# A change to a kernel

A Trainium2 kernel in raw Bass. Each change is traced through the code before it is run; then its result is given, and at the end why.

## The inputs

From the reference program:

~~~python
D_MODEL = 1024
BATCH = 1
SEQ = 256
DEPTH = 1
CHUNK = 64
N_LEFT_CHUNKS = 8
BAND = (N_LEFT_CHUNKS + 1) * CHUNK
ATT_HEADS = 8
HEAD_DIM = 64
ATT_WIDTH = ATT_HEADS * HEAD_DIM
MAX_REL = 128
SGU_BLOCK = 128
SGU_GROUPS = 8
SGU_WIDTH = 512
SGU_GROUP_DIM = SGU_WIDTH // SGU_GROUPS
IN_WIDTH = 3 * ATT_WIDTH + 2 * SGU_WIDTH
N_BRANCHES = 2
N_EXPERTS = 32
TOP_K = 4
D_EXPERT = D_MODEL
SWIGLU_LIMIT = 7.0
SWIGLU_ALPHA = 1.702
EXPERT_BLOCK = 256
N_MOD = 6
EPS = 1e-6
kernel_name = "hybrid_chunk_attn_gmlp_moe_block"
_drawn_inputs = setup_inputs
def setup_inputs(seed: int = 0) -> dict:
    key = jax.random.key(seed)
    ks = jax.random.split(key, 26)
    L, D = DEPTH, D_MODEL
    def nrm(k, shape, scale):
        return jax.random.normal(k, shape, jnp.float32) * scale
    return {
        "x": nrm(ks[0], (BATCH, SEQ, D), 1.0),
        "c": nrm(ks[1], (BATCH, D), 1.0),
        "w_ada": nrm(ks[2], (L, D, N_MOD * D), D ** -0.5),
        "b_ada": nrm(ks[3], (L, N_MOD * D), 0.02),
        "g_pre_mix": 1.0 + nrm(ks[4], (L, D), 0.05),
        "g_post_mix": 1.0 + nrm(ks[5], (L, D), 0.05),
        "w_in": nrm(ks[6], (L, D, IN_WIDTH), D ** -0.5),
        "rel_bias": nrm(ks[7], (L, ATT_HEADS, 2 * MAX_REL + 1), 0.5),
        "sgu_ln_g": 1.0 + nrm(ks[8], (L, SGU_WIDTH), 0.05),
        "sgu_ln_b": nrm(ks[9], (L, SGU_WIDTH), 0.02),
        "w_spatial": nrm(ks[10], (L, SGU_GROUPS, SGU_BLOCK, SGU_BLOCK), 0.5 * SGU_BLOCK ** -0.5),
        "b_spatial": 1.0 + nrm(ks[11], (L, SGU_GROUPS, SGU_BLOCK), 0.1),
        "w_branch_a": nrm(ks[12], (L, ATT_WIDTH, D), ATT_WIDTH ** -0.5),
        "w_branch_b": nrm(ks[13], (L, SGU_WIDTH, D), SGU_WIDTH ** -0.5),
        "w_gate": nrm(ks[14], (L, D, N_BRANCHES * D), D ** -0.5),
        "b_gate": nrm(ks[15], (L, N_BRANCHES * D), 0.02),
        "w_out": nrm(ks[16], (L, D, D), D ** -0.5),
        "g_pre_ffn": 1.0 + nrm(ks[17], (L, D), 0.05),
        "g_post_ffn": 1.0 + nrm(ks[18], (L, D), 0.05),
        "w_router": nrm(ks[19], (L, D, N_EXPERTS), D ** -0.5),
        "b_router": nrm(ks[20], (L, N_EXPERTS), 0.01),
        "w_gate_up": nrm(ks[21], (L, N_EXPERTS, D, 2 * D_EXPERT), D ** -0.5),
        "b_gate_up": nrm(ks[22], (L, N_EXPERTS, 2 * D_EXPERT), 0.02),
        "w_down": nrm(ks[23], (L, N_EXPERTS, D_EXPERT, D), D_EXPERT ** -0.5),
        "b_down": nrm(ks[24], (L, N_EXPERTS, D), 0.02),
    }
def setup_inputs(seed=0):
    import zlib
    import numpy as np
    out = dict(_drawn_inputs(seed))
    spreads = {}
    factors = {'b_gate': 4.127, 'b_gate_up': 6.096, 'b_down': 8.0, 'sgu_ln_g': 3.2, 'sgu_ln_b': 3.494}
    for name, (base, spread) in spreads.items():
        noise = np.random.default_rng([zlib.crc32(name.encode()), seed]).standard_normal(out[name].shape)
        drawn = base * np.exp(spread * noise) if base else spread * noise
        out[name] = __import__('jax').numpy.asarray(drawn.astype(out[name].dtype))
    for name, factor in factors.items():
        out[name] = (out[name] * factor).astype(out[name].dtype)
    return out
~~~

## The kernel

This version passes the check below. Parts that the changes do not touch are left out, as marked.

~~~python
from contextlib import ExitStack
import concourse.bass as bass
from concourse import mybir
ALU = mybir.AluOpType
ACT = mybir.ActivationFunctionType
F32 = mybir.dt.float32
I32 = mybir.dt.int32
BF16 = mybir.dt.bfloat16
AX = mybir.AxisListType
P = 128
TOK, D = 256, 1024
TT = TOK // P
KD = D // P
AW = 512
KA = AW // P
HEADS, HD = 8, 64
NREL = 257
GROUPS = 8
NMOD = 6
NEXP, TOPK = 32, 4
F = 1024
TB = 64
NARROW = 32
NBLK = TOK // TB
BR = 256
NBR = F // BR
LIMIT, ALPHA, EPS = 7.0, 1.702, 1e-6
NEG = -1e30
BW = 3 * P
PAGE = 4096
RING = 5
PAGES = [("dve", "ada", 0, 0), ("dve", "ada", 0, 1), ("dve", "ada", 1, 0), ("dve", "ada", 1, 1)]
# ... lines 33 to 36 left out
IN_COL = {"q": 0, "k": AW, "v": 2 * AW, "u": 3 * AW, "vv": 4 * AW}
def page_of(name, part=0, half=0):
    return [n for n, pg in enumerate(PAGES) if pg[1:] == (name, part, half)][0]
def consumed(n):
    who, name, i, _ = PAGES[n]
    if who == "dve":
        return "dve_page", sum(1 for pg in PAGES[:n + 1] if pg[0] == "dve")
    if name in ("ba", "bb"):
        return "branch", KD
    if name == "wo":
        return "wo", TT
    return "proj", 4 + 2 * sum(1 for pg in PAGES[:n + 1] if pg[0] == "pe") + (0 if name == "q" else 2)
def block_program(nc, x, c, w_ada, b_ada, g_pre_mix, g_post_mix, w_in, rel_rev, sgu_ln_g, sgu_ln_b,
                  w_spatial, b_spatial, w_branch_a, w_branch_b, w_gate, b_gate, w_out, g_pre_ffn,
                  g_post_ffn, w_router, b_router, w_gate_up, b_gate_up, w_down, b_down, out):
    with ExitStack() as ctx:
        def sb(name, shape, dt=F32):
            return ctx.enter_context(nc.sbuf_tensor(name, shape, dt))
        def psum(name, shape):
            return ctx.enter_context(nc.psum_tensor(name, shape, F32))
        def sem(name):
            return ctx.enter_context(nc.semaphore(name))
        arena = sb("arena", [P, 11 * PAGE])
        def page(n, cols=PAGE):
            return arena[:, n * PAGE:n * PAGE + cols]
        def part(start, cols):
            return arena[:, start:start + cols]
# ... lines 64 to 95 left out
        gain2 = sb("gain2", [P, D])
        ident = sb("ident", [P, P])
        ones = sb("ones", [P, P])
        iota = sb("iota", [P, TOK])
        rank = sb("rank", [P, TT, NEXP])
        gate_tab = sb("gate_tab", [P, TT, NEXP])
        nblk_i = sb("nblk_i", [P, NEXP], I32)
        wide_i = sb("wide_i", [P, NEXP], I32)
        bgu = sb("bgu", [32 + NBR, 2, BR])
        pick = sb("pick", [32 + NBR, NBR, TB])
        work = sb("work", [P, 3200])
        prob = work[:, 0:2 * BW].rearrange("p (b k) -> p b k", b=2)
        probT = work[:, 768:768 + BW]
        ln_g = work[:, 1152:1152 + AW]
        ln_b = work[:, 1664:1664 + AW]
        wr = work[:, 2176:2176 + KD * NEXP].rearrange("p (k e) -> p k e", k=KD)
        before = work[:, 2432:2432 + P]
        brow = work[0:HEADS, 0:BW]
        sel = work[:, 0:128].rearrange("p (t j) -> p t j", t=TT)
        selg = work[:, 128:384].rearrange("p (t c j) -> p t c j", t=TT, c=2)
        hgT = work[:, 384:896]
        actT = work[:, 384:896]
        selgT = work[:, 896:1152].rearrange("p (t n) -> p t n", t=TT)
        y_sb = work[:, 1152:1664]
        hg = work[:, 1664:2176]
        glu = work[:, 1664:2176].rearrange("p (h n) -> p h n", h=2)
        lin = work[:, 2176:2688].rearrange("p (h n) -> p h n", h=2)
        sig = work[:, 2688:3200].rearrange("p (h n) -> p h n", h=2)
        bd_rows = work[0:NEXP, 1152:1152 + D]
        gateT = work[0:NEXP, 2560:2560 + TOK].rearrange("p (t n) -> p t n", t=TT)
        chosen = work[:, 0:64].rearrange("p (t e) -> p t e", t=TT)
        expo = work[:, 64:128].rearrange("p (t e) -> p t e", t=TT)
        over = work[:, 128:384].rearrange("p (e m) -> p e m", m=8)
        nblk_f = work[:, 384:448].rearrange("p (w e) -> p w e", w=2)
        upto = work[:, 448:512].rearrange("p (t e) -> p t e", t=TT)
        small = sb("small", [P, 352])
        c_act = small[:, 0:8]
        c_sig = small[:, 8:16]
        cb_col = small[:, 16:40]
        c_col = small[:, 16:24]
        bg_col = small[:, 24:40]
        ssq = small[:, 40:52]
# ... lines 138 to 152 left out
        UP, TOKS, TURN = (0, 1), 2, 3
        pp = psum("pp", [P, 4, 512])
        po = psum("po", [P, 4, 512])
        bias_rows = nc.dram_tensor("bias_rows", [HEADS, P, BW], F32)
        x1_dram = nc.dram_tensor("x1_dram", [P, TT, D], F32)
# ... lines 158 to 167 left out
        s_wsm = sem("s_wsm")
        s_ssx, s_scale, s_h = sem("s_ssx"), sem("s_scale"), sem("s_h")
        s_proj, s_projev = sem("s_proj"), sem("s_projev")
        s_mv, s_lnsq, s_lnn, s_lng, s_lnd = sem("s_mv"), sem("s_lnsq"), sem("s_lnn"), sem("s_lng"), sem("s_lnd")
        s_sgu, s_yb = sem("s_sgu"), sem("s_yb")
        s_score, s_soft, s_exp, s_prob = sem("s_score"), sem("s_soft"), sem("s_exp"), sem("s_prob")
        s_pT, s_pTev, s_pv, s_ya = sem("s_pT"), sem("s_pTev"), sem("s_pv"), sem("s_ya")
        s_br, s_mg, s_merged = sem("s_br"), sem("s_mg"), sem("s_merged")
        s_wo, s_sqh, s_ug, s_ssy = sem("s_wo"), sem("s_sqh"), sem("s_ug"), sem("s_ssy")
        s_x1, s_ssx1, s_h2 = sem("s_x1"), sem("s_ssx1"), sem("s_h2")
        s_spill, s_h2p, s_h2T, s_lg, s_ngm, s_ex = (sem("s_spill"), sem("s_h2p"), sem("s_h2T"), sem("s_lg"),
                                                    sem("s_ngm"), sem("s_ex"))
        s_chosen, s_rank, s_tabs, s_gT, s_gTev = (sem("s_chosen"), sem("s_rank"), sem("s_tabs"), sem("s_gT"),
                                                  sem("s_gTev"))
        s_gates, s_bd, s_open = sem("s_gates"), sem("s_bd"), sem("s_open")
        s_dve = sem("s_dve")
        s_act = sem("s_act")
        s_gup = [[sem(f"s_gup{b}{i}") for i in range(4)] for b in range(2)]
        s_bgu = [sem(f"s_bgu{b}") for b in range(2)]
        s_dlo = [sem(f"s_dlo{b}") for b in range(2)]
        s_dhi = sem("s_dhi")
        s_sel, s_hg, s_hgs, s_turn, s_turned = sem("s_sel"), sem("s_hg"), sem("s_hgs"), sem("s_turn"), sem("s_turned")
        s_selT, s_selTev = sem("s_selT"), sem("s_selTev")
        s_gu, s_glu, s_lin, s_sig = sem("s_gu"), sem("s_glu"), sem("s_lin"), sem("s_sig")
        s_tmp, s_actv, s_aT, s_aTev = sem("s_tmp"), sem("s_actv"), sem("s_aT"), sem("s_aTev")
        s_y, s_ysb, s_yrow = sem("s_y"), sem("s_ysb"), sem("s_yrow")
        s_fin, s_sqf, s_uf, s_ssf = sem("s_fin"), sem("s_sqf"), sem("s_uf"), sem("s_ssf")
        s_x1b, s_yo, s_out = sem("s_x1b"), sem("s_yo"), sem("s_out")
# ... lines 196 to 206 left out
        def page_src(n):
            _, name, i, half = PAGES[n]
            if name == "ada":
                return ada_v[:, 4 * half:4 * half + 4, i * D:(i + 1) * D]
            if name == "gate":
                return gate_v[:, :, i * 512:(i + 1) * 512]
            if name == "wo":
                return wo_v[:, 4 * i:4 * i + 4, :]
            if name in ("ba", "bb"):
                return {"ba": ba_v, "bb": bb_v}[name]
            return in_v[:, :, IN_COL[name]:IN_COL[name] + AW]
        def page_k(n, k):
            cols = D if PAGES[n][1] in ("ada", "wo", "ba", "bb") else AW
            return page(n % RING)[:, k * cols:(k + 1) * cols]
        def page_landed(eng, n):
            eng.wait_ge(s_page[n % RING], 16 * (n // RING + 1))
        def page_free(eng, n):
            signal, count = consumed(n)
            eng.wait_ge({"dve_page": s_dve_page, "branch": s_br, "wo": s_wo, "proj": s_proj}[signal], count)
        block = ctx.enter_context(nc.Block())
        @block.sync
        def _(sp):
            def small_loads(n):
                if n == 0:
                    sp.dma_start(cb_rows[0:KD, :], c.rearrange("a (k p) -> (a k) p", p=P)).then_inc(s_c, 16)
                    sp.dma_start(cb_rows[KD:3 * KD, :], b_gate.rearrange("a (k p) -> (a k) p", p=P)).then_inc(s_c, 16)
                    sp.dma_start(bm, b_ada.rearrange("a (n d) -> (a n) d", d=D)).then_inc(s_bm, 16)
                if n == 2:
                    sp.dma_start(x_sb, x_v).then_inc(s_x, 16)
                if n == 3:
                    sp.dma_start(scale, g_pre_mix[0:1, :].to_broadcast([P, D])).then_inc(s_gain[0], 16)
                if n == 5:
                    sp.dma_start(ws, w_spatial[0].rearrange("g t s -> t g s")).then_inc(s_ws, 16)
                    sp.dma_start(brow[:, P - 1:BW], rel_rev[0]).then_inc(s_brow, 16)
                    sp.dma_start(gain1, g_post_mix[0:1, :].to_broadcast([P, D])).then_inc(s_gain[1], 16)
                if n == 7:
                    sp.dma_start(gain2[:], g_post_ffn[0:1, :].to_broadcast([P, D])).then_inc(s_gain[3], 16)
                    sp.dma_start(ln_g, sgu_ln_g[0:1, :].to_broadcast([P, AW])).then_inc(s_ln, 16)
                    sp.dma_start(ln_b, sgu_ln_b[0:1, :].to_broadcast([P, AW])).then_inc(s_ln, 16)
                    sp.dma_start(wr, w_router[0].rearrange("(k p) e -> p k e", p=P)).then_inc(s_wr, 16)
                    sp.dma_start(b_rt, b_router[0:1, :].to_broadcast([P, NEXP])).then_inc(s_wr, 16)
                    for r in range(2):
                        sp.dma_start(bsb[HD * r:HD * r + HD, :, :],
                                     bs_v[r:r + 1].to_broadcast([HD, KA, P])).then_inc(s_bs, 16)
            bs_v = b_spatial[0].rearrange("(m r) t -> r m t", r=2)
            def load_bgu(slot, e):
                sp.dma_start(bgu[32 * slot:32 * slot + NBR, :, :], bgu_v[e]).then_inc(s_bgu[slot], 16)
            def load_gu(slot, e, i):
                sp.dma_start(gu_w[slot][:, 2 * i:2 * i + 2, :, :].rearrange("p k s f -> p k (s f)"),
                             gu_v[e, :, 2 * i:2 * i + 2, :]).then_inc(s_gup[slot][i], 16)
            for n in range(len(PAGES)):
                small_loads(n)
                if n == page_of("gate", 3):
                    sp.wait_ge(s_sgu, KA // 2)
                    load_gu(1, 1, 1)
                if n == page_of("wo", 0):
                    sp.wait_ge(s_lnd, TT)
                    sp.dma_start(bd_rows, b_down[0]).then_inc(s_bd, 16)
                if n >= RING:
                    page_free(sp, n - RING)
                src = page_src(n)
                sp.dma_start(page(n % RING).rearrange("p (k n) -> p k n", k=src.shape[1]),
                             src).then_inc(s_page[n % RING], 16)
            def load_dlo(slot, e):
                sp.dma_start(dlo_w[slot], dn_v[e, :, 0:4, :]).then_inc(s_dlo[slot], 16)
            def load_dhi(e):
                sp.dma_start(dhi_w, dn_v[e, :, 4:8, :]).then_inc(s_dhi, 16)
            load_bgu(0, 0)
            load_bgu(1, 1)
            page_free(sp, page_of("gate", 3))
            load_gu(0, 0, 0)
            sp.wait_ge(s_pv, HEADS)
            load_gu(1, 1, 2)
            page_free(sp, page_of("ba"))
            for slot, i in ((0, 1), (0, 2), (1, 3)):
                load_gu(slot, slot, i)
            page_free(sp, page_of("wo", 1))
            load_gu(0, 0, 3)
            load_gu(1, 1, 0)
            sp.wait_ge(s_spill, 16 * TT)
            sp.wait_ge(s_h2, TT)
            load_dlo(0, 0)
            load_dhi(0)
            sp.wait_ge(s_lg, TT)
            load_dlo(1, 1)
            sp.wait_ge(s_tabs, 1)
            done = sp.alloc_register("sp_blocks")
            sp.reg_mov(done, 0)
            def count_blocks(e):
                nb = sp.value_load(nblk_i[0:1, bass.ds(e, 1)], min_val=1, max_val=NBLK)
                sp.reg_add(done, done, nb)
                return sp.snap(done, min_val=1, max_val=NEXP * NBLK)
            total = count_blocks(0)
            sp.wait_ge(s_y, total)
            load_dhi(1)
            with sp.Fori(0, NEXP // 2 - 1) as i:
                for slot in range(2):
                    e = i * 2 + (2 + slot)
                    total = sp.snap(done, min_val=1, max_val=NEXP * NBLK)
                    sp.wait_ge(s_gu, total * 2)
                    load_bgu(slot, e)
                    for q in range(4):
                        load_gu(slot, e, q)
                    sp.wait_ge(s_y, total)
                    load_dlo(slot, e)
                    total = count_blocks(i * 2 + (1 + slot))
                    sp.wait_ge(s_y, total)
                    load_dhi(e)
            sp.dma_start(x1_back, x1_dram[:, :, :]).then_inc(s_x1b, 16)
            for t in range(TT):
                sp.wait_ge(s_yo, t + 1)
                sp.dma_start(out_v[:, t, :], y_out[:, t, :]).then_inc(s_out, 16)
            sp.wait_ge(s_out, 16 * TT)
        @block.gpsimd
        def _(pool):
            g = nc.gpsimd
            g.memset(ident[:], 0.0).then_inc(s_pool, 1)
            g.memset(ones[:], 1.0).then_inc(s_pool, 1)
            g.memset(eps_col, EPS).then_inc(s_pool, 1)
            pool.wait_ge(s_pool, 3)
            g.affine_select(out=ident[:], in_=ident[:], compare_op=ALU.not_equal, fill=1.0, base=0,
                            pattern=[[-1, P]], channel_multiplier=1).then_inc(s_const, 1)
            g.affine_select(out=before, in_=ones[:], compare_op=ALU.is_gt, fill=0.0, base=0,
                            pattern=[[1, P]], channel_multiplier=-1).then_inc(s_const, 1)
            g.iota(iota[:], pattern=[[1, TOK]], base=0, channel_multiplier=0,
                   allow_small_or_imprecise_dtypes=True).then_inc(s_const, 1)
            for slot in range(2):
                pool.wait_ge(s_const, 3 + slot)
                rows = slice(32 * slot, 32 * slot + NBR)
                g.tensor_copy(pick[rows, :, :], ident[rows, rows].rearrange("r (i a) -> r i a", a=1).to_broadcast(
                    [NBR, NBR, TB])).then_inc(s_const, 1)
            pool.wait_ge(s_brow, 16)
            g.tensor_copy(brow[:, 0:P - 1], brow[:, P - 1:P].to_broadcast([HEADS, P - 1])).then_inc(s_bfill, 1)
# ... lines 340 to 352 left out
            for t in range(TT):
# ... lines 354 to 356 left out
                pool.wait_ge(s_lng, t + 1)
                g.tensor_tensor(vv[:, t, :], vv[:, t, :], ln_b, ALU.add).then_inc(s_lnd, 1)
            for m in range(KD):
                pool.wait_ge(s_mg, m + 1)
# ... lines 361 to 367 left out
        def _(act):
# ... lines 369 to 377 left out
            act.wait_ge(s_adasum, 1)
            a.copy(shift, po[:, 2:4, :].rearrange("p b n -> p (b n)")).then_inc(s_mod_a, 1)
            bank = 0
            def evac(dst, func, n_banks=1, **kw):
                nonlocal bank
                act.wait_ge(s_proj, bank + 1)
                a.activation(dst, pp[:, bank % 4, :], func, **kw).then_inc(s_projev, 1)
                bank += 1
            def heads(buf, b):
                return buf[:, 2 * b:2 * b + 2, :].rearrange("p m t -> p (m t)")
# ... lines 388 to 402 left out
            act.wait_ge(s_h, TT)
            a.copy(shift, po[:, 0:2, :].rearrange("p b n -> p (b n)")).then_inc(s_mod_a, 1)
            for t in range(TT):
                evac(vv[:, t, :], ACT.Gelu)
# ... lines 407 to 410 left out
            def softmax_exp(h):
                act.wait_ge(s_soft, h + 1)
                a.activation(prob[:, h % 2, 0:P], prob[:, h % 2, 0:P], ACT.Exp, bias=nmax[:, h % 2, 0:1],
                             accum_out=psm[:, h % 2, 0:1])
                a.activation(prob[:, h % 2, P:BW], prob[:, h % 2, P:BW], ACT.Exp, bias=nmax[:, h % 2, 1:2],
                             accum_out=psm[:, h % 2, 1:2]).then_inc(s_exp, 1)
            softmax_exp(0)
            for h in range(HEADS):
# ... lines 419 to 426 left out
                act.wait_ge(s_pT, h + 1)
                a.copy(probT, po[:, 2, 0:BW]).then_inc(s_pTev, 1)
                if h + 1 < HEADS:
                    softmax_exp(h + 1)
            a.preload_act_table(ACT.Sqrt)
            for t in range(TT):
                act.wait_ge(s_wo, t + 1)
                a.activation(squares[:, 0:512], po[:, 2 * t, :], ACT.Square,
                             accum_out=ssq[:, 2 + 2 * t:3 + 2 * t]).then_inc(s_sqh, 1)
                act.wait_ge(s_ug, 2 * t + 1)
                act.wait_ge(s_sqh, 2 * t + 1)
                a.activation(squares[:, 512:D], po[:, 2 * t + 1, :], ACT.Square,
                             accum_out=ssq[:, 3 + 2 * t:4 + 2 * t]).then_inc(s_sqh, 1)
                a.activation(part_ms[:, t:t + 1], ssq[:, 2 + 2 * t:3 + 2 * t], ACT.Identity, scale=1.0 / D,
# ... lines 441 to 449 left out
                             bias=eps_col).then_inc(s_ssx1, 1)
                if t == TT - 1:
                    a.preload_act_table(ACT.Exp)
                for q in range(2):
                    act.wait_ge(s_h2p, 2 * t + q + 1)
                    a.copy(h2T[:, 4 * q:4 * q + 4, t * P:(t + 1) * P],
                           pp[:, q, :].rearrange("p (k t) -> p k t", k=4)).then_inc(s_h2T, 1)
            act.wait_ge(s_ngm, 1)
            for t in range(TT):
                ins = a.activation(expo[:, t, :], logit[:, t, :], ACT.Exp, bias=r1[:, t:t + 1])
            ins.then_inc(s_ex, 1)
            act.wait_ge(s_gT, 1)
            a.copy(gateT.rearrange("p t n -> p (t n)"), pp[0:NEXP, TOKS, 0:TOK]).then_inc(s_gTev, 1)
            a.preload_act_table(ACT.Sigmoid)
            item = act.alloc_register("act_item")
            act.reg_mov(item, 0)
            first_half = act.alloc_register("act_first_half")
            act.reg_mov(first_half, 1)
            act.wait_ge(s_tabs, 1)
            with act.Fori(0, NEXP) as e:
                nb = act.value_load(nblk_i[0:1, bass.ds(e, 1)], min_val=1, max_val=NBLK)
                wide = act.value_load(wide_i[0:1, bass.ds(e, 1)], min_val=0, max_val=NBLK)
                def block_of(m, it, halves):
                    w = D * m // P
                    act.wait_ge(s_turn, it)
                    a.copy(hgT[:, 0:w], pp[:, TURN, 0:w]).then_inc(s_turned, 1)
                    act.wait_ge(s_selT, it + 1)
                    a.copy(selgT.rearrange("p t n -> p (t n)"), pp[:, TOKS, 0:TT * P]).then_inc(s_selTev, 1)
                    for hh in range(2):
                        act.wait_ge(s_glu, halves[hh])
                        a.activation(sig[:, hh, 0:w // 2], glu[:, hh, 0:w // 2], ACT.Sigmoid,
                                     scale=ALPHA).then_inc(s_sig, 1)
                    for hh in range(2):
                        act.wait_ge(s_aT, halves[hh])
                        a.copy(actT[:, hh * w // 2:(hh + 1) * w // 2],
                               pp[:, (TOKS, TURN)[hh], 0:w // 2]).then_inc(s_aTev, 1)
                    act.wait_ge(s_y, it)
                    if m == TB:
                        a.copy(y_sb, pp[:, UP[0], :]).then_inc(s_ysb, 1)
                        return
                    a.copy(y_sb[:, 0:w], pp[:, UP[0], 0:w])
                    a.copy(y_sb[0:m, w:2 * w], pp[m:2 * m, UP[0], 0:w])
                    a.copy(y_sb[2 * m:3 * m, w:2 * w], pp[3 * m:P, UP[0], 0:w]).then_inc(s_ysb, 1)
                with act.Fori(0, nb) as b:
                    act.reg_add(item, item, 1)
                    it = act.snap(item, min_val=1, max_val=NEXP * NBLK)
                    halves = (act.snap(first_half, min_val=1, max_val=2 * NEXP * NBLK), it * 2)
                    with act.If(b < wide):
                        block_of(TB, it, halves)
                    with act.Else():
                        block_of(NARROW, it, halves)
                    act.reg_add(first_half, first_half, 2)
            a.preload_act_table(ACT.Sqrt)
            for t in range(TT):
                act.wait_ge(s_fin, t + 1)
                a.activation(h_sb[:, t, 0:512], po[:, 2 * t, :], ACT.Square,
                             accum_out=ssq[:, 8 + 2 * t:9 + 2 * t]).then_inc(s_sqf, 1)
                act.wait_ge(s_uf, 2 * t + 1)
# ... lines 508 to 517 left out
        def _(dve):
            v = nc.vector
            chain = 0
            def link(ins):
                nonlocal chain
                chain += 1
                ins.then_inc(s_dve, 1)
                dve.wait_ge(s_dve, chain)
# ... lines 526 to 531 left out
            def modulation(n):
                if n >= 2:
                    dve.wait_ge(s_adasum, n - 1)
                for half in range(2):
                    pg = page_of("ada", n, half)
                    page_landed(dve, pg)
                    for k in range(4):
# ... lines 539 to 548 left out
                        else:
                            ins.then_inc(s_dve_page, 1)
                            dve.wait_ge(s_dve_page, 2 * n + half + 1)
            def mod_bank(n):
                return po[:, 2:4, :] if n % 2 == 0 else po[:, 0:2, :]
            def flat2(ap):
                return ap.rearrange("p b n -> p (b n)")
# ... lines 556 to 592 left out
            def scores_bias(h):
                dve.wait_ge(s_bmask, 1)
                dve.wait_ge(s_score, h + 1)
                if h >= 2:
                    dve.wait_ge(s_pT, h - 1)
                v.tensor_tensor(prob[:, h % 2, 0:P], po[:, h % 2, 0:P], bias[:, h, P:TOK], ALU.add)
                link(v.tensor_tensor(prob[:, h % 2, P:BW], po[:, h % 2, P:BW], bias[:, h, :], ALU.add))
                v.tensor_reduce(nmax[:, h % 2, 0:1], prob[:, h % 2, 0:P], AX.X, ALU.max, negate=True)
                v.tensor_reduce(nmax[:, h % 2, 1:2], prob[:, h % 2, P:BW], AX.X, ALU.max,
                                negate=True).then_inc(s_soft, 1)
            def normalise(h):
                dve.wait_ge(s_exp, h + 1)
                link(v.reciprocal(prc[:, h % 2, :], psm[:, h % 2, :]))
                v.tensor_scalar(prob[:, h % 2, 0:P], prob[:, h % 2, 0:P], prc[:, h % 2, 0:1], None, ALU.mult)
                v.tensor_scalar(prob[:, h % 2, P:BW], prob[:, h % 2, P:BW], prc[:, h % 2, 1:2], None,
                                ALU.mult).then_inc(s_prob, 1)
            def heads_out(m):
                dve.wait_ge(s_pv, 2 * m + 2)
                v.tensor_copy(yaT[:, m, :], po[:, 3, 0:TOK]).then_inc(s_ya, 1)
            scores_bias(0)
            dve.wait_ge(s_bs, 32)
            dve.wait_ge(s_projev, 16)
            for m in range(KA):
                dve.wait_ge(s_sgu, m // 2 + 1)
                src = po[:, 2 + m // 2, (m % 2) * TOK:(m % 2 + 1) * TOK].rearrange("p (b t) -> p b t", b=TT)
                dst = prob[:, 1, 0:TOK]
                link(v.tensor_tensor(dst.rearrange("p (b t) -> p b t", b=TT), src,
                                     bsb[:, m:m + 1, :].to_broadcast([P, TT, P]), ALU.add))
                v.tensor_tensor(ybT[:, m, :], ybT[:, m, :], dst, ALU.mult).then_inc(s_yb, 1)
                dve.wait_ge(s_yb, m + 1)
            for h in range(HEADS):
                if h >= 2 and h % 2 == 0:
                    heads_out(h // 2 - 1)
                if h + 1 < HEADS:
                    scores_bias(h + 1)
                normalise(h)
            heads_out(KA - 1)
            v.memset(selgT, 0.0).then_inc(s_ysb, 1)
            for m in range(KD):
                dve.wait_ge(s_br, m + 1)
                v.tensor_tensor(gates[:, m, :], pp[:, m % 4, 0:TOK], gates[:, m, :], ALU.mult)
                v.tensor_tensor(gates[:, KD + m, :], pp[:, m % 4, TOK:2 * TOK], gates[:, KD + m, :],
                                ALU.mult).then_inc(s_mg, 1)
            dve.wait_ge(s_mod_a, 2)
            for t in range(TT):
                dve.wait_ge(s_wo, t + 1)
                v.tensor_tensor(h_sb[:, t, 512:D], po[:, 2 * t + 1, :], gain1[:, 512:D], ALU.mult).then_inc(s_ug, 1)
                dve.wait_ge(s_sqh, 2 * t + 1)
                v.tensor_tensor(h_sb[:, t, 0:512], po[:, 2 * t, :], gain1[:, 0:512], ALU.mult).then_inc(s_ug, 1)
                dve.wait_ge(s_ug, 2 * t + 2)
                dve.wait_ge(s_ssy, t + 1)
# ... lines 644 to 664 left out
            for t in range(TT):
                link(v.tensor_tensor_scan(upto[:, t, :], ones[:, 0:NEXP], equal[:, t, :], 0.0, ALU.mult, ALU.add))
                link(v.scalar_tensor_tensor(out=equal[:, t, :], in0=upto[:, t, :], scalar=r1[:, 2 + t:3 + t],
                                            in1=equal[:, t, :], op0=ALU.is_le, op1=ALU.mult))
            v.tensor_tensor(chosen, above, equal, ALU.add).then_inc(s_chosen, 1)
            dve.wait_ge(s_chosen, 1)
            dve.wait_ge(s_ex, 1)
            link(v.tensor_tensor(expo, expo, chosen, ALU.mult))
            link(v.tensor_reduce(r1[:, 4:6], expo, AX.X, ALU.add))
            link(v.reciprocal(r1[:, 6:8], r1[:, 4:6]))
            for t in range(TT):
                ins = v.tensor_scalar(gate_tab[:, t, :], expo[:, t, :], r1[:, 6 + t:7 + t], None, ALU.mult)
            ins.then_inc(s_gates, 1)
            dve.wait_ge(s_gates, 1)
            dve.wait_ge(s_rank, 1)
            counts = nblk_f[:, 1, :]
            link(v.tensor_copy(counts, pp[:, 0, 2 * NEXP:3 * NEXP]))
            for m in range(8):
                ins = v.tensor_scalar(over[:, :, m], counts, float((TB, NARROW)[m // 4] + TB * (m % 4)), None, ALU.is_gt)
            link(ins)
            for w in range(2):
                ins = v.tensor_reduce(nblk_f[:, w, :], over[:, :, 4 * w:4 * w + 4], AX.X, ALU.add)
            link(ins)
            v.tensor_scalar(nblk_i[:], nblk_f[:, 0, :], 1.0, None, ALU.add)
            v.tensor_copy(wide_i[:], nblk_f[:, 1, :])
            link(v.scalar_tensor_tensor(out=rank[:], in0=pp[:, 0, 0:2 * NEXP].rearrange("p (t e) -> p t e", t=TT),
                                        scalar=1.0, in1=chosen, op0=ALU.add, op1=ALU.mult))
            v.tensor_scalar(rank[:], rank[:], -1.0, None, ALU.add).then_inc(s_tabs, 1)
            dve.wait_ge(s_open, 1)
            v.memset(y_sb, 0.0).then_inc(s_ysb, 1)
            dve.wait_ge(s_tabs, 1)
            dve.wait_ge(s_const, 5)
            item = dve.alloc_register("dve_item")
            dve.reg_mov(item, 0)
            first_half = dve.alloc_register("dve_first_half")
            dve.reg_mov(first_half, 1)
            with dve.Fori(0, NEXP) as e:
                nb = dve.value_load(nblk_i[0:1, bass.ds(e, 1)], min_val=1, max_val=NBLK)
                wide = dve.value_load(wide_i[0:1, bass.ds(e, 1)], min_val=0, max_val=NBLK)
                def block_of(m, it, halves):
                    w = D * m // P
                    dve.wait_ge(s_hg, it)
                    v.tensor_copy(hg[:, 0:w], pp[:, TOKS, 0:w]).then_inc(s_hgs, 1)
                    for hh in range(2):
                        n = halves[hh]
# ... lines 710 to 720 left out
                with dve.Fori(0, nb) as b:
                    dve.reg_add(item, item, 1)
                    it = dve.snap(item, min_val=1, max_val=NEXP * NBLK)
                    halves = (dve.snap(first_half, min_val=1, max_val=2 * NEXP * NBLK), it * 2)
                    dve.wait_ge(s_selT, it)
                    places = iota[:, bass.ds(b * TB, TB)]
                    for t in range(TT):
                        rk = rank[:, t, bass.ds(e, 1)]
                        gt = gate_tab[:, t, bass.ds(e, 1)]
                        v.tensor_scalar(sel[:, t, :], places, rk, None, ALU.is_equal)
                        for c in range(2):
                            ins = v.tensor_scalar(selg[:, t, c, :], places, rk, gt, ALU.is_equal, ALU.mult)
                    ins.then_inc(s_sel, 1)
                    with dve.If(b < wide):
                        block_of(TB, it, halves)
                    with dve.Else():
                        block_of(NARROW, it, halves)
                    dve.reg_add(first_half, first_half, 2)
            dve.wait_ge(s_x1b, 16)
            for t in range(TT):
                dve.wait_ge(s_fin, t + 1)
                v.tensor_tensor(y_out[:, t, 512:D], po[:, 2 * t + 1, :], gain2[:, 512:D], ALU.mult).then_inc(s_uf, 1)
                dve.wait_ge(s_sqf, 2 * t + 1)
                v.tensor_tensor(y_out[:, t, 0:512], po[:, 2 * t, :], gain2[:, 0:512], ALU.mult).then_inc(s_uf, 1)
                dve.wait_ge(s_uf, 2 * t + 2)
                dve.wait_ge(s_ssf, t + 1)
# ... lines 747 to 750 left out
        def _(pe):
            t_ = nc.tensor
            pe.wait_ge(s_const, 1)
            pe.wait_ge(s_c, 32)
            t_.transpose(pp[:, 0, 0:3 * KD], cb_rows, ident[0:3 * KD, 0:3 * KD]).then_inc(s_cT, 1)
            def modulation_sum(n):
                if n == 0:
# ... lines 758 to 774 left out
            def next_bank():
                nonlocal bank
                if bank >= 4:
                    pe.wait_ge(s_projev, bank - 3)
                bank += 1
                return pp[:, (bank - 1) % 4, :]
# ... lines 781 to 789 left out
            def page_T(name):
                pg = page_of(name)
                page_landed(pe, pg)
                for b in range(2):
                    ps = next_bank()
                    for i in range(2):
                        m = 2 * b + i
                        for k in range(KD):
                            mm = t_.matmul(ps[:, i * TOK:(i + 1) * TOK], page_k(pg, k)[:, m * P:(m + 1) * P],
                                           hT[:, k, :], start=(k == 0), stop=(k == KD - 1))
                    mm.then_inc(s_proj, 1)
            def page_rows(name):
                pg = page_of(name)
                page_landed(pe, pg)
                for t in range(TT):
                    ps = next_bank()
                    for k in range(KD):
                        mm = t_.matmul(ps, hT[:, k, t * P:(t + 1) * P], page_k(pg, k), start=(k == 0),
                                       stop=(k == KD - 1))
                    mm.then_inc(s_proj, 1)
# ... lines 810 to 824 left out
            def spatial():
                pe.wait_ge(s_lnd, TT)
                pe.wait_ge(s_wsm, 1)
                pe.wait_ge(s_mod_v, 2)
# ... lines 829 to 837 left out
            def scores(h):
                m, r = h // 2, HD * (h % 2)
                if h == 0:
                    pe.wait_ge(s_projev, 10)
                    pe.wait_ge(s_mod_v, 3)
                if h >= 2:
                    pe.wait_ge(s_soft, h - 1)
                t_.matmul(po[:, h % 2, 0:P], qT[r:r + HD, m, 0:P], kT[r:r + HD, m, 0:P], start=True, stop=True)
                t_.matmul(po[:, h % 2, P:BW], qT[r:r + HD, m, P:TOK], kT[r:r + HD, m, :], start=True,
                          stop=True).then_inc(s_score, 1)
            scores(0)
            scores(1)
            def gate_group(n):
                pg = page_of("gate", n // 2)
                if n % 2 == 0:
                    page_landed(pe, pg)
                ps = next_bank()
                for i in range(2):
                    m = 2 * (n % 2) + i
                    for k in range(KD):
                        mm = t_.matmul(ps[:, i * TOK:(i + 1) * TOK], page_k(pg, k)[:, m * P:(m + 1) * P], hT[:, k, :],
                                       start=(k == 0), stop=(k == KD - 1))
                mm.then_inc(s_proj, 1)
            gate_group(0)
            spatial()
            for h in range(HEADS):
# ... lines 864 to 879 left out
                for b in range(TT):
                    mm = t_.matmul(po[r:r + HD, 3, col + P:col + TOK], v_sb[:, b, h * HD:(h + 1) * HD],
                                   probT[:, (1 + b) * P:(2 + b) * P], start=(b == 0), stop=(b == 1))
                mm.then_inc(s_pv, 1)
# ... lines 884 to 888 left out
            for m in range(KD):
                if m >= 4:
                    pe.wait_ge(s_mg, m - 3)
                for half, (pg, src) in enumerate(((pga, yaT), (pgb, ybT))):
                    for k in range(KA):
                        mm = t_.matmul(pp[:, m % 4, half * TOK:(half + 1) * TOK], page_k(pg, k)[:, m * P:(m + 1) * P],
                                       src[:, k, :], start=(k == 0), stop=(k == KA - 1))
                mm.then_inc(s_br, 1)
            for i in range(2):
                page_landed(pe, page_of("wo", i))
            for t in range(TT):
                for k in range(KD):
                    if t == 0:
                        pe.wait_ge(s_merged, k + 1)
                    for half in range(2):
                        mm = t_.matmul(po[:, 2 * t + half, :], mergedT[:, k, t * P:(t + 1) * P],
                                       page_k(page_of("wo", k // 4), k % 4)[:, half * 512:(half + 1) * 512],
                                       start=(k == 0), stop=(k == KD - 1))
                mm.then_inc(s_wo, 1)
            pe.wait_ge(s_wr, 32)
            pe.wait_ge(s_mg, KD)
            for t in range(TT):
                pe.wait_ge(s_h2, t + 1)
                for q in range(2):
                    if t:
                        pe.wait_ge(s_h2T, q + 1)
                    for i in range(4):
                        mm = t_.transpose(pp[:, q, i * P:(i + 1) * P], h_sb[:, t, (4 * q + i) * P:(4 * q + i + 1) * P],
                                          ident[:])
                    mm.then_inc(s_h2p, 1)
                for k in range(KD):
                    if k % 4 == 0:
                        pe.wait_ge(s_h2T, 2 * t + k // 4 + 1)
                    mm = t_.matmul(pp[:, 2 + t, 0:NEXP], h2T[:, k, t * P:(t + 1) * P], wr[:, k, :], start=(k == 0),
                                   stop=(k == KD - 1))
                mm.then_inc(s_lg, 1)
            pe.wait_ge(s_const, 5)
            pe.wait_ge(s_chosen, 1)
            t_.matmul(pp[:, 0, 0:NEXP], before, chosen[:, 0, :], start=True, stop=True)
            for col, second in ((NEXP, before), (2 * NEXP, ones[:])):
                t_.matmul(pp[:, 0, col:col + NEXP], ones[:], chosen[:, 0, :], start=True, stop=False)
                mm = t_.matmul(pp[:, 0, col:col + NEXP], second, chosen[:, 1, :], start=False, stop=True)
            mm.then_inc(s_rank, 1)
            pe.wait_ge(s_gates, 1)
            for t in range(TT):
                mm = t_.transpose(pp[0:NEXP, TOKS, t * P:(t + 1) * P], gate_tab[:, t, :], ident[:])
            mm.then_inc(s_gT, 1)
            pe.wait_ge(s_gTev, 1)
            pe.wait_ge(s_bd, 16)
            for t in range(TT):
                for half in range(2):
                    mm = t_.matmul(po[:, 2 * t + half, :], gateT[:, t, :], bd_rows[:, half * 512:(half + 1) * 512],
                                   start=True, stop=False, skip_group_check=True)
                mm.then_inc((s_selT, s_open)[t], 1)
            pe.wait_ge(s_open, 1)
            pe.wait_ge(s_tabs, 1)
            def combine(it, last=False):
                pe.wait_ge(s_ysb, it + 1)
                for t in range(TT):
                    for j in range(2):
                        mm = t_.matmul(po[:, 2 * t + j, :], selgT[j * TB:(j + 1) * TB, t, :],
                                       y_sb[j * TB:(j + 1) * TB, :], start=False, stop=last, skip_group_check=True)
                    if last:
                        mm.then_inc(s_fin, 1)
            def block_of(m, it, halves, slot, landed, dhi_landed):
                tiles, w = P // m, D * m // P
                q = w // P
                pe.wait_ge(s_sel, it)
                for t in range(TT):
                    for j in range(tiles):
                        mm = t_.matmul(pp[j * m:(j + 1) * m, TOKS, 0:w], sel[:, t, 0:m],
                                       h_sb[:, t, j * w:(j + 1) * w], start=(t == 0), stop=(t == TT - 1))
                mm.then_inc(s_hg, 1)
                combine(it)
                pe.wait_ge(s_hgs, it)
                for i in range(q):
                    mm = t_.transpose(pp[:, TURN, i * P:(i + 1) * P], hg[:, i * P:(i + 1) * P], ident[:])
                mm.then_inc(s_turn, 1)
                pe.wait_ge(s_bgu[slot], landed)
                for t in range(TT):
                    mm = t_.transpose(pp[:, TOKS, t * P:(t + 1) * P], selg[:, t, :, :].rearrange("p c j -> p (c j)"),
                                      ident[:])
                mm.then_inc(s_selT, 1)
                rows = slice(32 * slot, 32 * slot + NBR)
                for hh in range(2):
                    for j in range(tiles):
                        r, off = divmod(j * w + hh * w // 2, BR)
                        t_.matmul(pp[j * m:(j + 1) * m, UP[hh], 0:w].rearrange("p (s f) -> p s f", s=2),
                                  pick[rows, r, 0:m], bgu[rows, :, off:off + w // 2], start=True, stop=False,
                                  skip_group_check=True)
                pe.wait_ge(s_turned, it)
                for hh in range(2):
                    for k in range(KD):
# ... lines 982 to 984 left out
                        for j in range(tiles):
                            col = j * w + hh * w // 2
                            mm = t_.matmul(pp[j * m:(j + 1) * m, UP[hh], 0:w].rearrange("p (s f) -> p s f", s=2),
                                           hgT[:, at:at + m], gu_w[slot][:, k, :, col:col + w // 2], start=False,
                                           stop=(k == KD - 1), skip_group_check=True)
                    mm.then_inc(s_gu, 1)
                def turn_half(hh):
                    pe.wait_ge(s_actv, halves[hh])
                    for i in range(q // 2):
                        mm = t_.transpose(pp[:, (TOKS, TURN)[hh], i * P:(i + 1) * P], sig[:, hh, i * P:(i + 1) * P],
                                          ident[:])
                    mm.then_inc(s_aT, 1)
# ... lines 997 to 1001 left out
                for n, k in enumerate(order):
# ... lines 1003 to 1010 left out
                    for j in range(tiles):
                        mm = t_.matmul(pp[j * m:(j + 1) * m, UP[0], 0:w], actT[:, at:at + m],
                                       wd[:, j * w:(j + 1) * w], start=(n == 0), stop=(n == KD - 1))
                mm.then_inc(s_y, 1)
            item = pe.alloc_register("pe_item")
            pe.reg_mov(item, 0)
# ... lines 1017 to 1034 left out
_INS = ["x", "c", "w_ada", "b_ada", "g_pre_mix", "g_post_mix", "w_in", "rel_bias", "sgu_ln_g", "sgu_ln_b",
        "w_spatial", "b_spatial", "w_branch_a", "w_branch_b", "w_gate", "b_gate", "w_out", "g_pre_ffn",
        "g_post_ffn", "w_router", "b_router", "w_gate_up", "b_gate_up", "w_down", "b_down"]
_OUTS = [((1, TOK, D), "float32")]
def kernel(**inputs):
# ... lines 1040 to 1045 left out
    for name in _INS:
# ... lines 1047 to 1051 left out
        args.append(nc.dram_tensor(f"in_{name}_dram", a.shape, _mybir.dt.from_np(a.dtype), kind="ExternalInput").ap())
    for i, (shape, dtype) in enumerate(_OUTS):
        dt = _mybir.dt.from_np(_np.dtype(dtype))
        args.append(nc.dram_tensor(f"out_{i}_dram", shape, dt, kind="ExternalOutput").ap())
# ... lines 1056 to 1059 left out
~~~

## The check

Each version is built for the chip and then run in the instruction-level simulator with its race detector on. The run must end, and the outputs must be finite and agree with the reference within bounds. A version can fail by a data race, a semaphore race, a deadlock, NaN or inf, wrong values, a read of memory that it has not written, or a refusal by the build. The simulator fills memory that was never written with NaN and refuses most reads of bytes that still belong to an earlier tile.

## Change 1, to the kernel above

~~~diff
--- before.py
+++ after.py
@@ -121,8 +121,6 @@
         glu = work[:, 1664:2176].rearrange("p (h n) -> p h n", h=2)
         lin = work[:, 2176:2688].rearrange("p (h n) -> p h n", h=2)
         sig = work[:, 2688:3200].rearrange("p (h n) -> p h n", h=2)
-        bd_rows = work[0:NEXP, 1152:1152 + D]
-        gateT = work[0:NEXP, 2560:2560 + TOK].rearrange("p (t n) -> p t n", t=TT)
         chosen = work[:, 0:64].rearrange("p (t e) -> p t e", t=TT)
         expo = work[:, 64:128].rearrange("p (t e) -> p t e", t=TT)
         over = work[:, 128:384].rearrange("p (e m) -> p e m", m=8)
@@ -177,9 +175,8 @@
         s_x1, s_ssx1, s_h2 = sem("s_x1"), sem("s_ssx1"), sem("s_h2")
         s_spill, s_h2p, s_h2T, s_lg, s_ngm, s_ex = (sem("s_spill"), sem("s_h2p"), sem("s_h2T"), sem("s_lg"),
                                                     sem("s_ngm"), sem("s_ex"))
-        s_chosen, s_rank, s_tabs, s_gT, s_gTev = (sem("s_chosen"), sem("s_rank"), sem("s_tabs"), sem("s_gT"),
-                                                  sem("s_gTev"))
-        s_gates, s_bd, s_open = sem("s_gates"), sem("s_bd"), sem("s_open")
+        s_chosen, s_rank, s_tabs, s_gT = sem("s_chosen"), sem("s_rank"), sem("s_tabs"), sem("s_gT")
+        s_gates, s_bd, s_zero = sem("s_gates"), sem("s_bd"), sem("s_zero")
         s_dve = sem("s_dve")
         s_act = sem("s_act")
         s_gup = [[sem(f"s_gup{b}{i}") for i in range(4)] for b in range(2)]
@@ -231,9 +228,8 @@
                     sp.dma_start(cb_rows[0:KD, :], c.rearrange("a (k p) -> (a k) p", p=P)).then_inc(s_c, 16)
                     sp.dma_start(cb_rows[KD:3 * KD, :], b_gate.rearrange("a (k p) -> (a k) p", p=P)).then_inc(s_c, 16)
                     sp.dma_start(bm, b_ada.rearrange("a (n d) -> (a n) d", d=D)).then_inc(s_bm, 16)
-                if n == 2:
+                if n == 4:
                     sp.dma_start(x_sb, x_v).then_inc(s_x, 16)
-                if n == 3:
                     sp.dma_start(scale, g_pre_mix[0:1, :].to_broadcast([P, D])).then_inc(s_gain[0], 16)
                 if n == 5:
                     sp.dma_start(ws, w_spatial[0].rearrange("g t s -> t g s")).then_inc(s_ws, 16)
@@ -260,8 +256,10 @@
                     sp.wait_ge(s_sgu, KA // 2)
                     load_gu(1, 1, 1)
                 if n == page_of("wo", 0):
-                    sp.wait_ge(s_lnd, TT)
-                    sp.dma_start(bd_rows, b_down[0]).then_inc(s_bd, 16)
+                    sp.wait_ge(s_zero, 2)
+                    for j in range(2):
+                        sp.dma_start(y_sb[j * TB:j * TB + NEXP, :],
+                                     b_down[0][:, j * 512:(j + 1) * 512]).then_inc(s_bd, 16)
                 if n >= RING:
                     page_free(sp, n - RING)
                 src = page_src(n)
@@ -297,21 +295,21 @@
                 sp.reg_add(done, done, nb)
                 return sp.snap(done, min_val=1, max_val=NEXP * NBLK)
             total = count_blocks(0)
-            sp.wait_ge(s_y, total)
-            load_dhi(1)
             with sp.Fori(0, NEXP // 2 - 1) as i:
                 for slot in range(2):
                     e = i * 2 + (2 + slot)
                     total = sp.snap(done, min_val=1, max_val=NEXP * NBLK)
                     sp.wait_ge(s_gu, total * 2)
                     load_bgu(slot, e)
-                    for q in range(4):
+                    load_gu(slot, e, 0)
+                    sp.wait_ge(s_y, total)
+                    load_dhi(e - 1)
+                    for q in range(1, 4):
                         load_gu(slot, e, q)
-                    sp.wait_ge(s_y, total)
                     load_dlo(slot, e)
-                    total = count_blocks(i * 2 + (1 + slot))
-                    sp.wait_ge(s_y, total)
-                    load_dhi(e)
+                    count_blocks(i * 2 + (1 + slot))
+            sp.wait_ge(s_y, sp.snap(done, min_val=1, max_val=NEXP * NBLK))
+            load_dhi(NEXP - 1)
             sp.dma_start(x1_back, x1_dram[:, :, :]).then_inc(s_x1b, 16)
             for t in range(TT):
                 sp.wait_ge(s_yo, t + 1)
@@ -459,7 +457,9 @@
                 ins = a.activation(expo[:, t, :], logit[:, t, :], ACT.Exp, bias=r1[:, t:t + 1])
             ins.then_inc(s_ex, 1)
             act.wait_ge(s_gT, 1)
-            a.copy(gateT.rearrange("p t n -> p (t n)"), pp[0:NEXP, TOKS, 0:TOK]).then_inc(s_gTev, 1)
+            for j in range(2):
+                a.copy(selgT[j * TB:j * TB + NEXP, :, :].rearrange("p t n -> p (t n)"),
+                       pp[0:NEXP, TURN, 0:TOK]).then_inc(s_ysb, 1)
             a.preload_act_table(ACT.Sigmoid)
             item = act.alloc_register("act_item")
             act.reg_mov(item, 0)
@@ -627,7 +627,8 @@
                     scores_bias(h + 1)
                 normalise(h)
             heads_out(KA - 1)
-            v.memset(selgT, 0.0).then_inc(s_ysb, 1)
+            v.memset(y_sb, 0.0).then_inc(s_zero, 1)
+            v.memset(selgT, 0.0).then_inc(s_zero, 1)
             for m in range(KD):
                 dve.wait_ge(s_br, m + 1)
                 v.tensor_tensor(gates[:, m, :], pp[:, m % 4, 0:TOK], gates[:, m, :], ALU.mult)
@@ -690,8 +691,6 @@
             link(v.scalar_tensor_tensor(out=rank[:], in0=pp[:, 0, 0:2 * NEXP].rearrange("p (t e) -> p t e", t=TT),
                                         scalar=1.0, in1=chosen, op0=ALU.add, op1=ALU.mult))
             v.tensor_scalar(rank[:], rank[:], -1.0, None, ALU.add).then_inc(s_tabs, 1)
-            dve.wait_ge(s_open, 1)
-            v.memset(y_sb, 0.0).then_inc(s_ysb, 1)
             dve.wait_ge(s_tabs, 1)
             dve.wait_ge(s_const, 5)
             item = dve.alloc_register("dve_item")
@@ -922,6 +921,10 @@
                     mm = t_.matmul(pp[:, 2 + t, 0:NEXP], h2T[:, k, t * P:(t + 1) * P], wr[:, k, :], start=(k == 0),
                                    stop=(k == KD - 1))
                 mm.then_inc(s_lg, 1)
+            zeros = selgT.rearrange("p t n -> p (t n)").bitcast(BF16)
+            for b in range(4):
+                mm = t_.matmul(po[:, b, :], zeros[:, 0:P], zeros, start=True, stop=False, skip_group_check=True)
+            mm.then_inc(s_selT, 1)
             pe.wait_ge(s_const, 5)
             pe.wait_ge(s_chosen, 1)
             t_.matmul(pp[:, 0, 0:NEXP], before, chosen[:, 0, :], start=True, stop=True)
@@ -931,16 +934,9 @@
             mm.then_inc(s_rank, 1)
             pe.wait_ge(s_gates, 1)
             for t in range(TT):
-                mm = t_.transpose(pp[0:NEXP, TOKS, t * P:(t + 1) * P], gate_tab[:, t, :], ident[:])
+                mm = t_.transpose(pp[0:NEXP, TURN, t * P:(t + 1) * P], gate_tab[:, t, :], ident[:])
             mm.then_inc(s_gT, 1)
-            pe.wait_ge(s_gTev, 1)
-            pe.wait_ge(s_bd, 16)
-            for t in range(TT):
-                for half in range(2):
-                    mm = t_.matmul(po[:, 2 * t + half, :], gateT[:, t, :], bd_rows[:, half * 512:(half + 1) * 512],
-                                   start=True, stop=False, skip_group_check=True)
-                mm.then_inc((s_selT, s_open)[t], 1)
-            pe.wait_ge(s_open, 1)
+            pe.wait_ge(s_bd, 32)
             pe.wait_ge(s_tabs, 1)
             def combine(it, last=False):
                 pe.wait_ge(s_ysb, it + 1)
~~~

### Trace

1. Diff, in order.
   - The views `bd_rows` (work 1152:2176, rows 0-31) and `gateT` (work 2560:2816) go.
   - `s_gTev` and `s_open` go; `s_zero` arrives.
   - The `x_sb` and `scale` loads move from n==2 and n==3 to n==4.
   - Before page wo 0, SP waits `s_zero` 2 instead of `s_lnd`, then loads `b_down` halves into `y_sb` rows 0-31 and 64-95; `s_bd` totals 32.
   - The expert loop on SP issues `load_dhi(e - 1)` earlier, and `load_dhi(NEXP - 1)` after the loop.
   - ACT copies the gate transpose from bank TURN (3) into `selgT` rows 0-31 and 64-95, incrementing `s_ysb` twice.
   - DVE memsets `y_sb` and `selgT` after attention, through `s_zero`; its late `y_sb` memset and the `s_open` wait go.
   - PE zeroes the four `po` banks with bf16 views of `selgT` and increments `s_selT`; the gate transposes move from bank 2 to bank 3; the bias matmuls and two waits go.

2. The moved small loads. Is there a wait at n==4 that could block them? `if n >= RING` needs n of at least 5, so pages 0 to 4 and these loads issue unconditionally. The bytes, names and increments are unchanged. They arrive later only.

3. SP's new wait. Could `s_zero` 2 close a cycle? DVE reaches the memsets after `heads_out(KA - 1)`, which needs `s_pv` 8. PE needs the q, k, v and gate pages for that. The page order is in left-out lines; the printed tail frees gate 3, then ba, then wo 1, and waits `s_pv` between the first two, which fits wo pages at the end of the list. Branch pages and wo are consumed after attention: `s_br` comes after the heads loop. The modulations use `po` banks that scores and spatial need (`s_mod_v` 2 and 3), so the ada pages cannot sensibly come after wo. No printed line makes a cycle; the order itself is not printed.

4. The memset of `y_sb`, work 1152:1664. Old contents are `ln_g`; is every reader finished? PE `spatial` waits `s_lnd` TT, which comes after the `ln_g` product behind `s_lng`, and DVE has waited `s_sgu` before heads. `probT` is 768:1152, ending exactly where `y_sb` begins. `selgT` 896:1152 overlaps `probT`, whose last reader is counted in `s_pv` 8, waited by `heads_out(3)`. Both memsets are ordered.

5. Does something overwrite `y_sb` or `selgT` between memset and first combine? `chosen`, `expo`, `over`, `nblk_f`, `upto` lie in 0:512; `wr` and `before` lie in 2176:2560. The first `hg` copy is at 1664. Left-out views cannot be excluded, but rows 0-31 of 1152:2176 already held `bd_rows` over this span in the passing version, and `selgT` already had to stay finite.

6. The `b_down` DMA. The shapes are [32, 512] on both sides, and SP has `s_zero` 2, so the memset precedes. Both DMAs increment `s_bd` by 16, and PE's `pe.wait_ge(s_bd, 32)` needs both in full.

7. The zero matmuls read `selgT`, yet PE has no `s_zero` wait. Is the memset ordered before them? SP waits `s_zero` 2 and only then issues page wo 0; PE runs `page_landed(pe, page_of("wo", i))` before the wo matmuls, which precede these. So memset, SP, the `s_page` increment and PE form a chain. Closed.
   - Operands: 256 fp32 columns bitcast to 512 bf16; stationary [128,128], moving [128,512], output 512 fp32, one bank. Zero bits are zero in bf16. `start=True` sets the written bits, so later `start=False` fp32 matmuls add onto zero.
   - Whether `bitcast` accepts this view is not shown; the view is contiguous.

8. Are `po` reads finished by then? The wo results are read by ACT squares and DVE products. DVE waits `s_sqh` and `s_ssy`, and h2 depends on that result; PE has waited `s_h2` for both tiles. The PSUM page of the Trainium skill makes same-bank overlap an error, so this order matters, and it holds.

9. Gate transposes into bank 3. That bank held logits for t = 1. DVE read them before the exponentials that lead to `s_gates`, which PE waits. ACT reads bank 3 after `s_gT`. Next PE writer of bank 3: the `hg` transposes in block 1, after `combine(1)`, which waits `s_ysb` 2, meaning both ACT copies. Before it, PE writes bank 2 only. So `s_gTev` is no longer needed.

10. ACT's copies. Input partitions 0-31, output starts 0 and 64; both are quadrant starts, and the kernel already shifts partitions in its narrow copies. WAR against the zero matmuls: `s_gT` follows them on PE, whose matmuls complete in program order. WAW with the memset: chained through step 7.

11. Counts. `s_ysb`: formerly two memsets gave 2; now two ACT copies give 2. Block 1 adds to 3, and `combine(2)` waits 3; for item n the wait is n + 1. Its only printed incrementer is now ACT. `s_selT`: the zero matmul gives 1; DVE block 1 waits 1, ACT waits 2 after the block's transposes. Same base. Could the earlier `s_selT` let DVE overwrite `chosen`? DVE already waited `s_rank`, and `sel` follows `s_tabs`.

12. Arithmetic. `combine(1)` adds `selgT[j*64:(j+1)*64]` transposed times `y_sb` rows of the same half into `po[:, 2t+j]`. Rows 0-31 hold gates and `b_down[:, 0:512]`; rows 64-95 hold gates and columns 512:1024. The others are zero. That is the gated bias. In narrow blocks `y_sb[32:64, 256:512]` is left as it was: finite from the memset or from an earlier wide block's copy, multiplied by zero gates.
   - ACT overwrites `selgT` after `s_selT` 2, behind combine on PE; `y_sb` after `s_y` 1. Both ordered.

13. The expert loop.
   - First trip, e = 2: `total` covers expert 0; `s_gu` 2·total frees slot 0, then `s_y` total frees dhi, so dhi 1 loads; then gu 1-3, dlo 2; count 1.
   - Middle, e = 17 (i = 7, slot 1): `total` covers experts 0-15; dhi 16; count 16.
   - Last, e = 31: dhi 30, count 30; after the loop `s_y` through 30, dhi 31.
   - dhi order stays 0 to 31, each after its predecessor's use. Could PE starve? Expert e-1 needs its dhi, which waits only on expert e-2. Its gu and dlo came one trip earlier. `x1_back` is issued under the same `s_y` count as formerly. `e - 1` as an index stays within 1 to 30.

14. Weighing. No fault is certain or possible on the printed lines. The riskiest new access is PE's read of `selgT` for the zero matmuls, closed by `page_landed(pe, page_of("wo", i))` behind SP's `sp.wait_ge(s_zero, 2)`. What remains is the hidden page order and the builder's treatment of the bitcast. The forecast is a pass.

Verdict before the run: it passes the check (chance of passing: 85 in 100).

### Result

The version passed the check.

## Why change 1 passed

A near version failed with a data race:

~~~text
PsumBankConflict: PSUM bank conflict (core 0): PE WRITE(pp) and the earlier Activation READ(pp) both use PSUM bank 2, partitions 0-31, and nothing orders them: the earlier instruction is Activation instruction #83 and engine PE is only synchronized with Activation instructions through #81.
Prior Instruction I-504 : ACT TensorCopy out=[dt.float32@work_set+205696:[[3200, 32], [1, 256]]] in=[dt.float32@pp_set+1024:[[2048, 32], [1, 256]]]  update:S[s_ysb]++1
[cut]
~~~

From that version to this one:

~~~diff
--- before.py
+++ after.py
@@ -460,5 +460,5 @@
             for j in range(2):
                 a.copy(selgT[j * TB:j * TB + NEXP, :, :].rearrange("p t n -> p (t n)"),
-                       pp[0:NEXP, TOKS, 0:TOK]).then_inc(s_ysb, 1)
+                       pp[0:NEXP, TURN, 0:TOK]).then_inc(s_ysb, 1)
             a.preload_act_table(ACT.Sigmoid)
             item = act.alloc_register("act_item")
@@ -935,5 +935,5 @@
             pe.wait_ge(s_gates, 1)
             for t in range(TT):
-                mm = t_.transpose(pp[0:NEXP, TOKS, t * P:(t + 1) * P], gate_tab[:, t, :], ident[:])
+                mm = t_.transpose(pp[0:NEXP, TURN, t * P:(t + 1) * P], gate_tab[:, t, :], ident[:])
             mm.then_inc(s_gT, 1)
             pe.wait_ge(s_bd, 32)
~~~

The weak place is the loss of `pe.wait_ge(s_gTev, 1)`, the old kernel's order between ACT's read of the transposed gates and PE's next write of that bank. After the gate transposes PE waits only `s_bd`, `s_tabs` and, in block 1, `s_sel`; none of these comes from ACT's two copies. Block 1 then writes bank 2 with the `hg` matmuls to `pp[j * m:(j + 1) * m, TOKS, 0:w]` before `combine(it)`.

The passing version puts the gates in `TURN`, bank 3. PE's next write there is `t_.transpose(pp[:, TURN, ...], hg...)`, after `combine(it)`, whose `pe.wait_ge(s_ysb, it + 1)` asks for 2 in block 1: both ACT copies.

The near version used `TOKS` in the same two lines. Its message names ACT's copy from `pp_set+1024` (2 × 512, bank 2) with `s_ysb`, Activation #83, while PE is synchronised only through #81. Output offset 205696 = 64 × 3200 + 896, so this is the `j = 1` copy into `selgT`. The PE writer is likely the first `hg` matmul; the message does not name it.

The rule, from the message and the PSUM page of the Trainium skill: two engines on one bank and quadrant need an order between them. What the near version would do on a chip was not run.

The trace in hindsight. The forecast was right. Step 9 decided it: it placed the next PE write of bank 3 behind `combine(1)` with `s_ysb` 2, and noted that PE writes only bank 2 before that.

One step is false. Step 1 says SP "issues `load_dhi(e - 1)` earlier"; formerly it was issued before `load_bgu(slot, e)`, and now it follows that and `load_gu(slot, e, 0)`, with the same `s_y` wait through expert e-2. Step 13's counts hold.

Steps 3 and 7 left the unprinted page order and the `bitcast` view open; the run settles that neither stops the build or the simulator. Steps 5 and 8 rested partly on left-out lines.

To carry over. When a change removes the semaphore that ordered an evacuation of a PSUM bank, find the next writer of that bank in the engine's program order and check that some remaining wait before it covers the evacuating copy, directly or through a later instruction.
